# A change to a kernel

A Trainium2 kernel in raw Bass. Each change is traced through the code before it is run; then its result is given, and at the end why.

## The inputs

From the reference program:

~~~python
D_MODEL = 1024
BATCH = 1
SEQ = 128
DEPTH = 2
DEC_BATCH = 1
DEC_SEQ = 512
PAST_LEN = 128
GRID_W = 64
N_MIXERS = 2
N_MLA_LAYERS = (DEPTH + 1) // 2
N_NAT_LAYERS = DEPTH // 2
MLA_HEADS = 16
MLA_NOPE_DIM = 64
MLA_ROPE_DIM = 32
MLA_V_DIM = 64
MLA_Q_LORA = 384
MLA_KV_LORA = 256
MLA_IN_DIM = MLA_Q_LORA + MLA_KV_LORA + MLA_ROPE_DIM
MLA_SCALE = (MLA_NOPE_DIM + MLA_ROPE_DIM) ** -0.5
ROPE_THETA = 10000.0
NAT_HEADS = 16
NAT_HEAD_DIM = D_MODEL // NAT_HEADS
NAT_SCALE = NAT_HEAD_DIM ** -0.5
WIN_H = 8
WIN_W = 16
Q_COLS = WIN_W
K_COLS = 2 * WIN_W
N_COL_BLOCKS = GRID_W // Q_COLS
N_EXPERTS = 16
N_GROUPS = 4
EXPERTS_PER_GROUP = N_EXPERTS // N_GROUPS
TOPK_GROUPS = 1
TOP_K = 2
D_EXPERT = 256
Q_BLOCK = 128
NORM_EPS = 1e-6
NEG_INF = -1e30
kernel_name = 'hybrid_mla_natten_grouped_moe_diffusion_step'
~~~

The reference program's inputs, by name, type and shape:

~~~text
x_prompt: float32 [1, 128, 1024]
x_sample: float32 [1, 512, 1024]
cache_mla_ckv: float32 [1, 1, 128, 256]
cache_mla_krope: float32 [1, 1, 128, 32]
cache_nat_k: float32 [1, 1, 128, 16, 64]
cache_nat_v: float32 [1, 1, 128, 16, 64]
c: float32 [1, 1024]
c_ctx: float32 [1024]
w_ada: float32 [2, 1024, 6144]
b_ada: float32 [2, 6144]
norm_mix: float32 [2, 1024]
norm_ffn: float32 [2, 1024]
norm_final: float32 [1024]
mla_w_in: float32 [1, 1024, 672]
mla_q_norm: float32 [1, 384]
mla_w_uq: float32 [1, 384, 1536]
mla_kv_norm: float32 [1, 256]
mla_w_ukv: float32 [1, 256, 2048]
mla_w_o: float32 [1, 1024, 1024]
nat_w_qkv: float32 [1, 1024, 3072]
nat_rpb: float32 [1, 16, 15, 31]
nat_w_o: float32 [1, 1024, 1024]
w_router: float32 [1024, 16]
router_bias: float32 [16]
moe_w_gate: float32 [2, 16, 1024, 256]
moe_w_up: float32 [2, 16, 1024, 256]
moe_w_down: float32 [2, 16, 256, 1024]
~~~

## The kernel

This version passes the check below. Parts that the changes do not touch are left out, as marked.

~~~python
from contextlib import ExitStack
import numpy as np
import concourse.bass as bass
from concourse import mybir
F32 = mybir.dt.float32
I32 = mybir.dt.int32
U32 = mybir.dt.uint32
ALU = mybir.AluOpType
ACT = mybir.ActivationFunctionType
AXX = mybir.AxisListType.X
P = 128
D = 1024
KD = D // P
NT = 5
CTX = 4
TOK = NT * P
DEPTH = 2
# ... lines 18 to 21 left out
QL, KVL = 384, 256
# ... lines 23 to 25 left out
E, G4, DE = 16, 4, 256
EPS = 1e-6
NEG = -1e30
# ... lines 29 to 41 left out
C_ID, C_TRI, C_ONE = 0, 128, 256
# ... lines 43 to 52 left out
C_FREE = 1078
# ... lines 54 to 61 stand in the diff
    c[:, C_ID:C_ID + P] = np.eye(P)
    c[:, C_TRI:C_TRI + P] = p[:, None] < p[None, :]
    c[:, C_ONE:C_ONE + P] = 1.0
    qc, kc = p // ROWS, np.arange(LOCAL) // ROWS
# ... lines 66 to 68 left out
        at = C_MASK + n * LOCAL
# ... lines 70 to 91 left out
    k[:, K_IOTA:K_IOTA + P] = np.arange(1, P + 1)
    k[:, K_LT:K_LT + E * E] = (np.arange(E)[None, :] < np.arange(E)[:, None]).reshape(-1)
# ... lines 94 to 99 stand in the diff
        def sem(name):
            return ctx.enter_context(nc.semaphore(name))
        def sb(name, n, parts=P, dt=F32):
            return ctx.enter_context(nc.sbuf_tensor(name, [parts, n], dt))
        const = sb("const", NCONST)
        X = sb("resid", NT * D)
        W = sb("weights", 3 * 4096)
        HT = sb("ht", KD * TOK)
        R = sb("rows", 6 * D)
        BIG = sb("big", 20480)
# ... lines 110 to 114 left out
        latG = sb("latG", QL + KVL)
        st = sb("stats", 160)
        rt = sb("route", 1340 + 96)
        rti = sb("slot_of", 6 * NT, P, U32)
        rtx = sb("tiles", 40, 1, I32)
        wrt = sb("wrouter", KD * E)
        info = sb("info", 30)
        rbias = rt[:, 1420:1436]
        PS = ctx.enter_context(nc.psum_tensor("PS", [P, 8 * 512], F32))
        mod = modT[:, :].rearrange("p (x c k) -> p x c k", x=2, c=2)
        ident = const[:, C_ID:C_ID + P]
        ones = const[:, C_ONE:C_ONE + 1].to_broadcast([P, P])
        tri = const[:, C_TRI:C_TRI + P]
        def x_(t):
            return X[:, t * D:(t + 1) * D]
        def row(i):
            return R[:, i * D:(i + 1) * D]
# ... lines 132 to 136 left out
        def big(off, n, k=None):
            assert off + n <= 20480
            v = BIG[:, off:off + n]
            return v if k is None else v.rearrange("p (k n) -> p k n", k=k)
        def bank(b, n=512, at=0):
            return PS[:, b * 512 + at:b * 512 + at + n]
        hT = HT[:, :].rearrange("p (k t) -> p k t", k=KD)
        OT = hT
        HB = [big(7296 + i * D, D) for i in range(NT)]
        HM = [big(5120 + i * D, D) for i in range(NT)]
        tmpw = [big(13824 + i * 512, 512) for i in range(2)]
# ... lines 148 to 167 left out
        kcT = big(19456, 1024, KD)
        biasb = [R[:, i * 1152:(i + 1) * 1152].rearrange("p (v k) -> p v k", v=3) for i in range(4)]
        Pn = [[W[:, 4096 + (2 * i + j) * 384:4096 + (2 * i + j + 1) * 384] for j in range(2)] for i in range(3)]
        PTn = [W[:, 6400 + i * 896:6400 + (i + 1) * 896] for i in range(2)]
        gat = HB[0:2]
        gatT = big(11776, D, KD)
        sig = big(12800, DE)
        actv = big(13056, DE)
        actT = big(13312, DE, 2)
        yb = [big(13568 + i * D, D) for i in range(2)]
        grow = big(512, D)
        last_tok = big(1536, 15)
        moved_tok = big(1552, 13)
# ... lines 181 to 189 left out
        lgT = [big(7040 + i * P, P) for i in range(2)]
# ... lines 191 to 193 left out
        zero = big(3400, D)
        rk = big(0, NK)
# ... lines 196 to 201 stand in the diff
        gfin = HT[:, 4096:4096 + D]
        at_token = big(2304, NT * P)
        def part_at(l, t):
            at = (0, 2, 4, 6, (6, 0)[l])[t] * 512
            return PS[:, at:at + D]
        modD = nc.dram_tensor("modrows", [DEPTH, 2, 6 * D], F32).ap()
        toepD = nc.dram_tensor("toeplitz", [H, 2 * ROWS, TLEN], F32).ap()
        hD, xD = ([nc.dram_tensor(f"{n}rows{l}", [TOK + 2 * P, D], F32).ap() for l in range(DEPTH)] for n in "hx")
        s_const, s_x, s_vec, s_par, s_ck = (sem(n) for n in ("const_in", "x_in", "vec_in", "gains_and_router_in", "mlacache_in"))
# ... lines 211 to 215 left out
        n_sd, n_rs, n_ha, n_hd, n_tr, n_ta, n_td = (sem(f"norm_{n}") for n in (
            "sqrt", "rstd", "scaled", "h_dve", "transposed", "hT_act", "hT_dve"))
        n_st = sem("norm_stored")
        STORED = ("f0", "f1", "fin")
        def stored(norm):
            return 16 * NT * (2, 4, 5)[STORED.index(norm)]
        def upto(norm, tiles):
# ... lines 223 to 228 stand in the diff
            return STORED.index(norm) * NT + tiles
        x_rdy = sem("x_ready")
        r_ab = sem("rows_in")
        r_g = sem("gates_in")
        m_acc = sem("ada_sums_on_dve")
        m_mm, m_b, m_cp, m_st, m_tr, m_md = (sem(f"ada_{n}") for n in ("products", "bias_in", "rows", "stored", "transposed", "columns"))
        w_in = [sem(f"w_in{i}") for i in range(5)]
        w_half = sem("w_in3_second_half")
        g_mm, g_ea, g_ed = (sem(f"products_{x}") for x in ("done", "taken_act", "taken_dve"))
        AT_MM = {"win": 0, "uq": 10, "wo0": 42, "vproj": 52, "wo1": 62}
        AT_EA = {"win": 0, "uq": 5, "vproj": 21}
        AT_ED = {"win": 0, "uq": 5, "wo0": 21, "vproj": 31, "wo1": 32}
# ... lines 241 to 254 left out
        b_in = [sem(f"bias_in{i}") for i in range(4)]
        b_ok = sem("bias_masked")
        qk_mm, qk_ea = sem("qkT_done"), sem("qkT_act")
        kc_in, kc_tr, kc_ta = sem("natcache_in"), sem("kc_ko_transposed"), sem("kcT_kout_act")
# ... lines 259 to 265 stand in the diff
        e_gw, e_dw, e_gi, e_ys = ([[sem(f"moe{l}_{n}{i}") for i in range(2)] for l in range(DEPTH)] for n in (
            "gateup_in", "down_in", "rows_in", "y_stored"))
        e_tab, e_next = ([sem(f"moe{l}_{n}") for l in range(DEPTH)] for n in ("tables_ready", "last_tiles_moved"))
        c_in = [sem(f"x_back{t}") for t in range(NT)]
        e_sel = sem("last_slots_in_token_order")
        c_part, c_sum = sem("last_rows_in_token_order"), sem("x_summed")
        (e_tr, e_ta, e_td, e_gu, e_sg, e_ga, e_ac, e_at, e_ae, e_dn, e_gr, e_yd) = (
            [sem(f"moe{l}_{n}") for l in range(DEPTH)] for n in (
                "rowsT", "rowsT_act", "rowsT_dve", "gateup", "sigmoid", "silu", "acts", "actsT", "actsT_sbuf",
                "down", "gate_rows", "y_rows"))
# ... lines 276 to 278 left out
        LOADS = [[("ada", 0, j) for j in FRONT] + [("win", 0, 0), ("win", 0, 1), ("uq", 0, 0), ("uq", 0, 1), ("ukv", 0, 0)]
# ... lines 280 to 282 left out
        SLOTS_ = [[0, 1, 2, 3, 0, 1, 2, 0, 2] + [0, 1] * 4 + [0, 1] + [2] * 4,
# ... lines 284 to 298 left out
        def w_rank(g, n):
            every = SLOTS_[0] + SLOTS_[1]
# ... lines 301 to 318 left out
        def last_in(slot, g, n):
            every = [(i, x) for y in range(2) for i, x in zip(SLOTS_[y], LOADS[y])]
# ... lines 321 to 337 left out
        def rinv_spread(l, w):
            at = 108 + 2 * (w % 2)
            dst = spread_rinv[l][:, w % 2 * P:(w % 2 + 1) * P].rearrange("p (x n) -> p x n", x=2)
# ... lines 341 to 345 left out
        def _(sp):
# ... lines 347 to 376 left out
            for l in range(DEPTH):
# ... lines 378 to 385 left out
                if l == 1:
                    for h in range(4, H, 2):
                        sp.wait_ge(a_mx, 2 * NW + 10 * (h // 2 - 1))
# ... lines 389 to 395 stand in the diff
                    load_gu(3)
# ... lines 397 to 451 left out
        def _(pool):
            chain = [0]
            def link(ins):
                chain[0] += 1
                ins.then_inc(s_pool, 1)
                pool.wait_ge(s_pool, chain[0])
# ... lines 458 to 506 left out
            def rotate(src, dst, t, nh):
                cs, sn = (const[:, c + 16 * t:c + 16 * t + 16].rearrange("p (x i) -> p x i", x=2).unsqueeze(1).to_broadcast([P, nh, 2, 8])
                          for c in (C_COS, C_SIN))
                tm = [ropet[:, n, 0:nh] for n in range(4)]
# ... lines 511 to 517 left out
            def halves(v, nh):
# ... lines 519 to 525 left out
            pool.nop().then_inc(l_qr, 1)
            pool.wait_ge(g_ea, AT_EA["uq"] + 10)
            pool.wait_ge(g_ed, AT_ED["uq"] + 10)
            for t in range(4):
                v = q[:, t, :].rearrange("p (h n) -> p h n", h=H)[:, :, NOPE:QD].rearrange("p h (x f i) -> p h x f i", x=2, f=2)
                link(rotate(v, v, t, H))
# ... lines 532 to 537 stand in the diff
                pool.dma_start(nvc, a["natv"]).then_inc(kc_in, 16)
# ... lines 539 to 541 left out
                def bias_masks(h):
                    pool.wait_ge(b_in[h % 4], 48 * (h // 4 + 1) + 16)
                    for n, v in enumerate((0, 2)):
                        mask = const[:, C_MASK + n * LOCAL:C_MASK + (n + 1) * LOCAL]
                        b = biasb[h % 4][:, v, P:]
# ... lines 547 to 552 stand in the diff
                for j in range(2):
                    pool.wait_ge(g_ea, AT_EA["vproj"] + 9)
                    pool.wait_ge(g_ed, AT_ED["vproj"] + 1)
                    cols = slice(j * 512, (j + 1) * 512)
# ... lines 557 to 559 left out
                pool.dma_start(o["v"], nv[:, CTX, :]).then_inc(s_out, 16)
                for h in range(H):
                    bias_masks(h)
            pay = rt[:, 1290:1310]
            for l in range(DEPTH):
                if l == 1:
                    attention_1()
# ... lines 567 to 582 stand in the diff
                rows_of(tok_at[:, 2:3], 0)
                def add_rows(token, par):
                    pool.indirect_dma_start(xD[l], bass.IndirectOffsetOnAxis(ap=token.bitcast(U32), axis=0),
# ... lines 586 to 628 left out
        def _(pe):
            def transpose(dst, src, n=P):
                return pe.transpose(dst, src, const[0:n, C_ID:C_ID + n])
# ... lines 632 to 661 left out
            def mod_transpose(i):
                pe.wait_ge(m_cp, i + 1)
                if col_rank(i) >= 2:
# ... lines 665 to 702 stand in the diff
                pe.wait_ge(rr_m, (NT + 1) * l + t + 2)
                if t >= 2:
                    pe.wait_ge(rr_hot, 7 * l + t)
# ... lines 706 to 721 stand in the diff
                    ins = pe.matmul(bank(6, 2 * TILES), place[:, n, :], paid[:, n], start=(n == 0), stop=(n == 2 * NT - 1))
                ins.then_inc(rr_cnt, 1)
            def first_rows(l, tiles, halves=(0, 1)):
# ... lines 725 to 734 stand in the diff
                for t in range(NT):
                    ins = pe.matmul(bank(6, 1), hot[1][:, t, :], pay2[:, t:t + 1], start=(t == 0), stop=(t == NT - 1))
                ins.then_inc(rr_cnt, 1)
# ... lines 738 to 922 left out
            def out_projection(l):
                name = f"wo{l}"
# ... lines 925 to 970 stand in the diff
                    pe.wait_ge(e_gi[l][par], gi)
                    for c in range(KD):
                        ins = transpose(bank(3, P, c * P), gat[par][:, c * P:(c + 1) * P])
                    ins.then_inc(e_tr[l], 1)
# ... lines 975 to 1151 left out
        def _(act):
            chain = [0]
            def link(ins):
                chain[0] += 1
                ins.then_inc(s_act, 1)
                act.wait_ge(s_act, chain[0])
            def rms(s, t):
# ... lines 1159 to 1161 left out
                act.activation(sd[:, t:t + 1], ss[:, t:t + 1], ACT.Sqrt, scale=1.0 / D, bias=const[:, C_EPS:C_EPS + 1]).then_inc(n_sd, 1)
            def warm(func):
                act.activation(st[:, 140:141], const[:, C_EPS:C_EPS + 1], func)
            def f_stage(l):
                s = f"f{l}"
                def store(t):
# ... lines 1168 to 1206 stand in the diff
                        act.wait_ge(c_sum, NT + t + 1)
                        rms("fin", t)
                    if t >= 2:
                        v = t - 2
                        act.wait_ge(n_ha, plain("fin", v + 1))
                        act.dma_start(o["y"][v * P:(v + 1) * P, :], HB[v]).then_inc(n_st, 16)
                act.wait_ge(n_st, stored("fin"))
# ... lines 1214 to 1332 left out
            def moe(l):
                def rows_T(ready, b=3):
                    act.wait_ge(e_tr[l], ready)
                    act.activation(gatT[:, 0:4, :], bank(b).rearrange("p (c n) -> p c n", c=4), ACT.Copy).then_inc(e_ta[l], 1)
                def sigmoid(ready, free):
                    act.wait_ge(e_gu[l], ready)
                    if free is not None:
                        act.wait_ge(e_ga[l], free)
                    act.activation(sig, bank(0, DE), ACT.Sigmoid).then_inc(e_sg[l], 1)
                act.wait_ge(n_st, stored(f"f{l}"))
                rows_T(1, 4)
                for n in range(STAT):
                    sigmoid(n + 1, n or None)
                    rows_T(n + 2)
# ... lines 1347 to 1363 left out
            def v_out(u):
                act.wait_ge(g_mm, AT_MM["vproj"] + u + 1)
                t, j = WIN[u]
                act.activation(nv[:, t, j * 512:(j + 1) * 512], bank(4 + u % 2), ACT.Copy).then_inc(g_ea, 1)
            for t in range(NT + 1):
                if t < NT:
                    act.wait_ge(c_sum, t + 1)
# ... lines 1371 to 1377 stand in the diff
                    ins.then_inc(n_ta, 1)
# ... lines 1379 to 1383 left out
            act.activation(kcT[:, :, :], bank(0, D).rearrange("p (c n) -> p c n", c=KD), ACT.Copy).then_inc(kc_ta, 1)
            for n in range(16):
                act.wait_ge(qk_mm, n + 1)
                u = QK[n]
                dst = qT[:, u, :] if u < 8 else kT[:, u - 8, :]
# ... lines 1389 to 1412 left out
        def _(dve):
            chain = [0]
            def link(ins):
                chain[0] += 1
                ins.then_inc(s_dve, 1)
                dve.wait_ge(s_dve, chain[0])
            def tt(dst, x, y, op):
                return dve.tensor_tensor(dst, x, y, op)
            def rstd(s, t):
                i = NORMS.index(s)
                sd, rs = (st[:, n + 5 * i:n + 5 * i + 5] for n in (25, 50))
                dve.wait_ge(n_sd, upto(s, t + 1))
                dve.reciprocal(rs[:, t:t + 1], sd[:, t:t + 1]).then_inc(n_rs, 1)
            def norm_fin():
                i = NORMS.index("fin")
                rs = st[:, 50 + 5 * i:55 + 5 * i]
# ... lines 1429 to 1612 left out
            for w in range(NW + 2):
# ... lines 1614 to 1629 left out
                    o_out(0, w - 2)
# ... lines 1631 to 1640 stand in the diff
                    ins = dve.tensor_scalar(tok_at[:, r::2].bitcast(U32), toks[:, r:STAT:2], spare, 2048.0, ALU.min, ALU.add)
# ... lines 1642 to 1648 left out
            def f_stage(l):
                s = f"f{l}"
                i = NORMS.index(s)
# ... lines 1652 to 1670 stand in the diff
                    return dve.tensor_reduce(dst, src, AXX, op)
                def x_half(t, j):
                    u = 2 * t + j
                    dve.wait_ge(g_mm, AT_MM[f"wo{l}"] + u + 1)
# ... lines 1675 to 1782 stand in the diff
                w4 = wide.rearrange("p (e f) -> p e f", f=E)
                link(tt(w4, rk[:, K_LT:K_LT + E * E].rearrange("p (e f) -> p e f", f=E), ext.unsqueeze(1).to_broadcast([P, E, E]), ALU.mult))
# ... lines 1785 to 1790 stand in the diff
                link(tt(pos, pos, rank, ALU.add))
                link(tt(pos, pos, const[:, C_T128:C_T128 + E].unsqueeze(1).to_broadcast([P, NT, E]), ALU.add))
                for c in range(2):
                    link(tt(tm, oh[c], pos, ALU.mult))
# ... lines 1795 to 1821 left out
            def moe(l):
# ... lines 1823 to 1836 left out
                def gate_rows(token, first, second):
# ... lines 1838 to 1841 left out
                    dve.tensor_scalar(grow, row(4), rs_[:, 120:121], None, ALU.mult).then_inc(e_gr[l], 1)
                    dve.wait_ge(e_gr[l], second)
                    dve.scalar_tensor_tensor(out=grow, in0=row(5), scalar=rs_[:, 121:122], in1=grow, op0=ALU.mult, op1=ALU.add).then_inc(e_gr[l], 1)
                def y_out(ready, gates, par, free):
                    dve.wait_ge(e_dn[l], ready)
                    dve.wait_ge(e_gr[l], gates)
                    if free is not None:
# ... lines 1849 to 1855 stand in the diff
# ... lines 1856 to 1900 left out
            for t in range(NT + 1):
                if t < NT - 1:
                    x_sum(0, t + 1)
                if t < NT:
                    rstd("m1", t)
                    dve.wait_ge(n_rs, upto("m1", t + 1))
                    at = 50 + 5 * NORMS.index("m1") + t
                    dve.tensor_scalar(HM[t], x_(t), st[:, at:at + 1], None, ALU.mult).then_inc(n_ha, 1)
                if t == NT:
# ... lines 1910 to 1916 stand in the diff
                    ins.then_inc(n_td, 1)
# ... lines 1918 to 1995 left out
    ins = {n[3:]: nc.dram_tensor(n, v.shape, F32, kind="ExternalInput").ap() for n, v in arrays.items()}
# ... lines 1997 to 2004 left out
~~~

## The check

Each version is built for the chip and then run in the instruction-level simulator with its race detector on. The run must end, and the outputs must be finite and agree with the reference within bounds. A version can fail by a data race, a semaphore race, a deadlock, NaN or inf, wrong values, a read of memory that it has not written, or a refusal by the build. The simulator fills memory that was never written with NaN and refuses most reads of bytes that still belong to an earlier tile.

## Change 1, to the kernel above

~~~diff
--- before.py
+++ after.py
@@ -54,8 +54,8 @@
 C_SEL = 300
 C_PICK = 286
 NCONST = 1083
-K_IOTA, K_LT, K_STEP, K_BASE, K_FIRST = 0, 128, 384, 388, 404
-NK = 420
+K_IOTA, K_LT, K_STEP, K_BASE, K_FIRST, K_TIE = 0, 128, 384, 388, 404, 420
+NK = 436
 def constants():
     c = np.zeros((P, NCONST + NK), np.float32)
     p = np.arange(P)
@@ -94,6 +94,7 @@
     k[:, K_STEP:K_STEP + 4] = np.arange(1, NT) * P
     k[:, K_BASE:K_BASE + E] = P * (E - 1) - first_tile
     k[:, K_FIRST:K_FIRST + E] = E - np.arange(E)
+    k[:, K_TIE:K_TIE + 16] = (np.arange(4)[None, :] < np.arange(4)[:, None]).reshape(-1)
     return c
 def build(nc, a, o):
     with ExitStack() as ctx:
@@ -196,6 +197,9 @@
         hot = [big(at, NT * P).rearrange("p (t n) -> p t n", t=NT) for at in (512, 1152)]
         rs_ = big(1792, 128)
         pay2 = big(1920, NT)
+        f_rows, f_col = latG[0:32, 0:P], latG[:, 128:160].rearrange("p (c x k) -> p c x k", c=2, x=2)
+        wrf = latG[:, 160:416].rearrange("p (c k e) -> p c k e", c=2, e=E)
+        wsum, lbias = (latG[:, at:at + 2 * E].rearrange("p (c e) -> p c e", c=2) for at in (416, 448))
         upto_M = [rt[:, MZ:MZ + E]] + [big(6400 + t * E, E) for t in range(NT - 1)]
         GU = [big(2304, 4096), big(15616, 4096), W[:, 0:4096], W[:, 4096:8192], HT[:, 0:4096]]
         DN = [W[:, 8192:10240], W[:, 10240:12288], R[:, 0:2048], R[:, 2048:4096]]
@@ -223,6 +227,8 @@
             return NORMS.index(norm) * NT + tiles
         def hcol(norm, tiles):
             return upto(norm, tiles) + (3 if norm != "m0" else 0)
+        def turned(norm, halves):
+            return {"m0": 0, "f0": NT, "m1": 3 * NT, "f1": 4 * NT}[norm] + halves
         def plain(norm, tiles):
             return ("m0", "m1", "fin").index(norm) * NT + tiles
         def hrow(norm, tiles):
@@ -259,7 +265,8 @@
         ko_out = sem("kout_stored")
         vs_in = sem("v_shifted")
         rr_lt, rr_lc, rr_lg, rr_sg, rr_m, rr_cnt, rr_tot, rr_tab, rr_hot, rr_info = (sem(n) for n in (
-            "logitsT_parts", "logitsT_copied", "logits", "scores", "choice", "ranks", "choices_summed", "tile_table", "first_slots", "first_info"))
+            "logitsT_parts", "logitsT_copied", "logits", "scores", "choice", "ranks", "shift_logits_and_choices_summed", "tile_table", "first_slots", "first_info"))
+        rr_ls = sem("logits_scaled")
         u_in = [sem(f"expert_gateup_in{i}") for i in range(5)]
         d_in = [sem(f"expert_down_in{i}") for i in range(4)]
         DNS = (4, 4, 3, 3)
@@ -389,7 +396,7 @@
                         bias_in_head(h)
                         bias_in_head(h + 1)
                     sp.wait_ge(a_o, 2 * NW)
-                    sp.wait_ge(r_g, 32 * 3)
+                    sp.wait_ge(r_g, 96 + 64)
                     sp.wait_ge(r_ab, 80 * 2)
                     load_gu(0)
                     load_gu(1)
@@ -532,6 +539,12 @@
             pool.nop().then_inc(l_qr, 1)
             for i in range(4, 12):
                 mod_rows(i)
+            def router_in(l):
+                pool.wait_ge(m_st, 32 * 8 * (l + 1))
+                for c in range(2):
+                    at = ((l * 2 + c) * 48 + 24) * P
+                    pool.dma_start(latG[16 * c:16 * c + 16, 0:P], bass.AP(modD.tensor, at, [[P, 16], [1, P]])).then_inc(r_g, 16)
+            router_in(0)
             def attention_1():
                 pool.wait_ge(c_in[NT - 1], 16)
                 pool.dma_start(kcr, a["natk"]).then_inc(kc_in, 16)
@@ -547,6 +560,7 @@
                         pool.tensor_tensor(b, b, mask, ALU.add).then_inc(b_ok, 1)
                 for i in range(16, 24):
                     mod_rows(i)
+                router_in(1)
                 pool.wait_ge(kc_ta, 2)
                 pool.dma_start(o["k"], kout).then_inc(ko_out, 16)
                 pool.wait_ge(ko_out, 16)
@@ -567,16 +581,17 @@
                 s = f"f{l}"
                 pool.wait_ge(a_o, NW * (l + 1))
                 pool.wait_ge(m_st, 32 * 8 * (l + 1))
+                pool.wait_ge(r_g, 96 * l + 32)
                 gates_in(f"m{l}", l, 16)
                 rows_in(s, l, 24)
                 pool.dma_start(rk, a["const"][:, NCONST:]).then_inc(r_ab, 16)
-                pool.wait_ge(x_rdy, hrow(s, NT))
+                pool.wait_ge(x_rdy, 2 * hrow(s, NT))
                 gates_in(s, l, 40)
                 def rows_of(token, par):
                     pool.indirect_dma_start(gat[par], None, hD[l], bass.IndirectOffsetOnAxis(
                         ap=token.bitcast(U32), axis=0)).then_inc(e_gi[l][par], 16)
                 pool.wait_ge(n_st, stored(s))
-                pool.wait_ge(n_tr, upto(s, NT))
+                pool.wait_ge(n_tr, turned(s, 2 * NT))
                 pool.wait_ge(rr_info, 2 * l + 1)
                 rows_of(first_tok, 1)
                 pool.wait_ge(rr_info, 2 * l + 2)
@@ -665,38 +680,40 @@
                     pe.wait_ge(m_md, col_rank(i) - 1)
                 transpose(PS[:, mod_at(i):mod_at(i) + P], modrow[:, :]).then_inc(m_tr, 1)
             def x_transposes(s, t):
-                if s[0] == "f":
-                    pe.wait_ge(n_hd, 2 * hrow(s, t + 1) - 1)
-                else:
-                    pe.wait_ge(n_ha, plain(s, t + 1))
-                back = 1 if s[0] == "f" else 2
-                if t >= back:
-                    pe.wait_ge(n_ta, hcol(s, t + 1 - back))
-                    pe.wait_ge(n_td, hcol(s, t + 1 - back))
-                b = 0 if s[0] == "f" else 2 * (t % 2)
+                pe.wait_ge(n_ha, plain(s, t + 1))
+                if t >= 2:
+                    pe.wait_ge(n_ta, hcol(s, t - 1))
+                    pe.wait_ge(n_td, hcol(s, t - 1))
+                b = 2 * (t % 2)
                 for c in range(KD):
-                    if s[0] == "f" and c == 4:
-                        pe.wait_ge(n_hd, 2 * hrow(s, t + 1))
                     ins = transpose(bank(b, P, c * P), (HM if s == "m1" else HB)[t][:, c * P:(c + 1) * P])
+                ins.then_inc(n_tr, 1)
+            def row_transposes(l, t, j):
+                s = f"f{l}"
+                pe.wait_ge(x_rdy, 2 * hrow(s, t) + j + 1)
+                if t:
+                    pe.wait_ge(n_td if j else n_ta, hcol(s, t))
+                for c in range(4 * j, 4 * j + 4):
+                    ins = transpose(bank(0, P, c * P), x_(t)[:, c * P:(c + 1) * P])
                 ins.then_inc(n_tr, 1)
             def logit_parts(l, t):
                 s = f"f{l}"
                 pe.wait_ge(n_ta, hcol(s, t + 1))
                 pe.wait_ge(n_td, hcol(s, t + 1))
                 if t == 0:
-                    pe.wait_ge(s_par, 64)
+                    pe.wait_ge(rr_tot, 2 * l + 1)
                     pe.wait_ge(rr_m, (NT + 1) * l + 1)
                 at = 3 * 512 + t % 2 * P
                 for k in range(2):
                     for g in range(4):
                         n = 2 * g + k
-                        ins = pe.matmul(PS[32 * g:32 * g + E, at:at + P], wrt[:, n * E:(n + 1) * E], hT[:, n, t * P:(t + 1) * P],
+                        ins = pe.matmul(PS[32 * g:32 * g + E, at:at + P], wrf[:, t // CTX, n], hT[:, n, t * P:(t + 1) * P],
                                         start=(k == 0), stop=(k == 1))
                 ins.then_inc(rr_lt, 1)
             def logits(l, t):
                 pe.wait_ge(rr_lc, NT * l + t + 1)
                 if t:
-                    pe.wait_ge(rr_sg, NT * l + t)
+                    pe.wait_ge(rr_ls, NT * l + t)
                 pe.matmul(bank(6, E, t * E), lgT[t % 2], const[:, C_SEL:C_SEL + E], start=True, stop=True).then_inc(rr_lg, 1)
             M = [rt[:, MZ + t * E:MZ + (t + 1) * E] for t in range(NT)]
             def counts(l, t):
@@ -706,16 +723,17 @@
                 if 1 <= t < NT - 1:
                     pe.matmul(bank(7, E, t * E), ones, upto_M[t - 1], start=True, stop=False)
                 pe.matmul(bank(7, E, t * E), tri, M[t], start=(t == 0), stop=True).then_inc(rr_cnt, 1)
+            def router_columns(l):
+                pe.wait_ge(r_g, 96 * l + 32)
+                pe.transpose(bank(6, 32, 6 * E), f_rows, const[0:32, C_ID:C_ID + 32]).then_inc(rr_cnt, 1)
+            def shift_logits(l):
+                pe.wait_ge(rr_tot, 2 * l + 1)
+                pe.matmul(bank(6, 2 * E, 6 * E), ones, latG[:, 416:416 + 2 * E], start=True, stop=True).then_inc(rr_cnt, 1)
             def totals(l):
-                pe.wait_ge(rr_tot, l + 1)
+                pe.wait_ge(rr_tot, 2 * l + 2)
                 pe.matmul(bank(2, E, E), ones, upto_M[NT - 1], start=True, stop=True).then_inc(rr_cnt, 1)
             def sums_below(l):
                 pe.matmul(bank(7, E, (NT - 1) * E), ones, upto_M[NT - 2], start=True, stop=False)
-            def zeroed(l):
-                for b in range(2):
-                    pe.wait_ge(g_ed, AT_ED[f"wo{l}"] + 2 * NT - 1 + b)
-                    pe.matmul(bank(4 + b), ones, const[:, C_TRI:C_TRI + 1].to_broadcast([P, 512]), start=True, stop=False)
-                    first_rows(l, (0, 1), (b,))
             def tile_tables(l):
                 pe.wait_ge(rr_hot, 7 * l + 7)
                 for n in range(2 * NT):
@@ -725,10 +743,13 @@
                 for t in tiles:
                     pe.wait_ge(rr_hot, 7 * l + t + 1)
                     for b in halves:
+                        pe.wait_ge(n_hd, 2 * hrow(f"f{l}", t) + b + 1)
+                        if t == 0:
+                            pe.wait_ge(g_ed, AT_ED[f"wo{l}"] + 2 * NT - 1 + b)
                         for c in range(4):
                             k = 4 * b + c
                             ins = pe.matmul(bank(4 + b, P, c * P), HB[t][:, k * P:(k + 1) * P], hot[0][:, t, :],
-                                            start=False, stop=(t == NT - 1 and c == 3))
+                                            start=(t == 0 and c == 0), stop=(t == NT - 1 and c == 3))
                 return ins
             def first_tokens(l):
                 pe.wait_ge(rr_hot, 7 * l + 6)
@@ -925,46 +946,44 @@
                 s = f"f{l}"
                 w = [w_(w_wait(pe, name, 0, j), KD, 512) for j in range(2)]
                 pe.wait_ge(a_o, NW * (l + 1))
+                router_columns(l)
                 for t in range(NT):
                     for j in range(2):
                         u = 2 * t + j
                         if u >= 2:
                             pe.wait_ge(g_ed, AT_ED[name] + u - 1)
                         for k in range(KD):
-                            if u == 2 * NT - 2 and k == 4:
-                                x_transposes(s, t - 1)
-                            if u == 2 * NT - 1 and k == 2:
+                            if t and j == 0 and k == 4:
+                                row_transposes(l, t - 1, 0)
+                                row_transposes(l, t - 1, 1)
+                            if t and j == 1 and k == 2:
                                 logits(l, t - 1)
-                            if u == 2 * NT - 1 and k == 6:
+                            if t >= 2 and j == 1 and k == 6:
                                 counts(l, t - 2)
                             ins = pe.matmul(bank(4 + j), OT[:, k, t * P:(t + 1) * P], w[j][:, k, :], start=(k == 0), stop=(k == KD - 1))
                         ins.then_inc(g_mm, 1)
+                        if u == 0:
+                            shift_logits(l)
                         if j == 0 and t:
                             if l == 0:
                                 mod_transpose(11 + t)
-                            if t < NT - 1:
-                                x_transposes(s, t - 1)
-                            else:
-                                logit_parts(l, t - 1)
-                    if 1 <= t < NT - 1:
-                        logit_parts(l, t - 1)
-                    if 2 <= t < NT - 1:
-                        counts(l, t - 2)
-                    if 1 <= t < NT - 1:
-                        logits(l, t - 1)
+                            logit_parts(l, t - 1)
                     if l == 0 and t < 4:
                         ada(1, t)
-                zeroed(l)
-                x_transposes(s, NT - 1)
+                row_transposes(l, NT - 1, 0)
                 counts(l, NT - 2)
+                first_rows(l, (0,), (0,))
+                row_transposes(l, NT - 1, 1)
+                first_rows(l, (0,), (1,))
                 logit_parts(l, NT - 1)
+                first_rows(l, (1,))
                 logits(l, NT - 1)
                 first_rows(l, (2, NT - 2))
                 sums_below(l)
                 counts(l, NT - 1)
+                totals(l)
                 first_rows(l, (NT - 1,)).then_inc(e_tr[l], 1)
                 first_tokens(l)
-                totals(l)
             def moe(l):
                 trips = None
                 def rows_T(par, gi):
@@ -1168,39 +1187,31 @@
                     act.wait_ge(n_hd, 2 * hrow(s, t + 1))
                     act.dma_start(hD[l][t * P:(t + 1) * P, :], HB[t]).then_inc(n_st, 16)
                 def columns(t):
-                    act.wait_ge(n_tr, upto(s, t + 1))
+                    act.wait_ge(n_tr, turned(s, 2 * t + 1))
                     act.activation(hT[:, 0:4, t * P:(t + 1) * P], bank(0).rearrange("p (c n) -> p c n", c=4), ACT.Copy).then_inc(n_ta, 1)
                 def scores(t):
-                    act.wait_ge(rr_lg, NT * l + t + 1)
-                    act.activation(rt[:, t * E:(t + 1) * E], bank(6, E, t * E), ACT.Sigmoid).then_inc(rr_sg, 1)
+                    act.wait_ge(rr_ls, NT * l + t + 1)
+                    sc = rt[:, t * E:(t + 1) * E]
+                    act.activation(sc, sc, ACT.Sigmoid).then_inc(rr_sg, 1)
                 def parts(t):
                     act.wait_ge(rr_lt, NT * l + t + 1)
                     act.activation(lgT[t % 2], bank(3, P, t % 2 * P), ACT.Copy).then_inc(rr_lc, 1)
-                def columns_2(t):
-                    act.activation(hT[:, 4:8, t * P:(t + 1) * P], bank(1).rearrange("p (c n) -> p c n", c=4), ACT.Copy).then_inc(n_td, 1)
                 warm(ACT.Sqrt)
                 for t in range(NT):
                     if t:
+                        columns(t - 1)
                         store(t - 1)
-                        columns(t - 1)
-                        if t == NT - 1:
-                            columns_2(t - 1)
                         parts(t - 1)
-                        if t == NT - 1:
-                            scores(t - 1)
-                            warm(ACT.Sqrt)
-                    act.wait_ge(x_rdy, hrow(s, t + 1))
+                        scores(t - 1)
+                        warm(ACT.Sqrt)
+                    if t == NT - 1:
+                        columns(t)
+                    act.wait_ge(x_rdy, 2 * hrow(s, t + 1))
                     act.dma_start(xD[l][t * P:(t + 1) * P, :], x_(t)).then_inc(n_st, 16)
                     rms(s, t)
-                    if 1 <= t < NT - 1:
-                        scores(t - 1)
-                        warm(ACT.Sqrt)
-                warm(ACT.Sigmoid)
+                    warm(ACT.Sigmoid)
+                scores(NT - 1)
                 store(NT - 1)
-                columns(NT - 1)
-                columns_2(NT - 1)
-                parts(NT - 1)
-                scores(NT - 1)
             def norm_fin():
                 for t in range(NT + 2):
                     if t < NT:
@@ -1371,7 +1382,7 @@
                     rms("m1", t)
                 if t >= 1:
                     v = t - 1
-                    act.wait_ge(n_tr, upto("m1", v + 1))
+                    act.wait_ge(n_tr, turned("m1", v + 1))
                     for k in range(4):
                         ins = act.activation(hT[:, k, v * P:(v + 1) * P], bank(2 * (v % 2), P, k * P), ACT.Identity,
                                              scale=mod[:, 1, v // CTX, k:k + 1], bias=mod[:, 0, v // CTX, k:k + 1])
@@ -1631,10 +1642,10 @@
                 if w < NW:
                     rinv(0, w)
             def info_out(l):
-                dve.wait_ge(rr_cnt, 8 * l + 6)
+                dve.wait_ge(rr_cnt, 10 * l + 9)
                 dve.tensor_scalar(first_tok.bitcast(U32), bank(6, 1), const[:, C_SPARE:C_SPARE + 1], 2048.0, ALU.min, ALU.add).then_inc(rr_info, 1)
             def tables_out(l):
-                dve.wait_ge(rr_cnt, 8 * l + 8)
+                dve.wait_ge(rr_cnt, 10 * (l + 1))
                 toks, gates = bank(6, TILES), bank(6, TILES, TILES)
                 for r in range(2):
                     spare = const[:, C_SPARE + r:C_SPARE + r + 1]
@@ -1652,19 +1663,22 @@
                 rs = st[:, 50 + 5 * i:55 + 5 * i]
                 def v3(at, n=80, t=NT):
                     return rt[:, at:at + n].rearrange("p (t e) -> p t e", t=t)
-                sc, bi, ms, tm, pos = (v3(c) for c in (0, 80, 160, 560, 640))
+                sc, bi, tm, pos = (v3(c) for c in (0, 80, 560, 640))
                 oh = [v3(320), v3(400)]
                 M = v3(MZ)
-                hi, lo = rs_[:, 0:8], rs_[:, 8:16]
-                g_a, g_b, g_c, gm = (rs_[:, 16 + 4 * n:20 + 4 * n] for n in range(4))
-                key = rs_[:, 32:48]
+                two = rs_[:, 0:16].rearrange("p (g j) -> p g j", j=4)
+                behind = rt[:, 160:240].rearrange("p (t g j) -> p t g j", t=NT, j=4)
+                gm = rt[:, 240:260].rearrange("p (t g) -> p t g", t=NT)
+                even = rt[:, 720:784].rearrange("p (g i j) -> p g i j", g=G4, i=4)
+                ahead = rt[:, 784:912].rearrange("p (g i j) -> p g i j", g=G4, i=4)
+                g_a, key = rs_[:, 16:20], rs_[:, 20:24]
                 mx, km = rs_[:, 48:49], rs_[:, 49:50]
                 u2 = rs_[:, 50:60].rearrange("p (t e) -> p t e", t=NT)
                 sm = [rt[:, 920 + 5 * n:925 + 5 * n] for n in range(12)]
                 ext, base = (rt[:, 1000 + 16 * n:1016 + 16 * n] for n in range(2))
                 tx, cmp_, at = rt[0:1, 1100:1140], rt[0:1, 1140:1284], rt[:, 1290:1310]
                 wide = big(2048, 256)
-                first = rk[:, K_FIRST:K_FIRST + E]
+                first = rk[:, K_FIRST:K_FIRST + G4]
                 rank = bank(7, 80).rearrange("p (t e) -> p t e", t=NT)
                 total = bank(2, E, E)
                 def reduce(dst, src, op):
@@ -1675,108 +1689,121 @@
                     tt(tmpw[j], bank(4 + j), row(4 + t // CTX)[:, j * 512:(j + 1) * 512], ALU.mult).then_inc(g_ed, 1)
                     dve.wait_ge(g_ed, AT_ED[f"wo{l}"] + u + 1)
                     xs = x_(t)[:, j * 512:(j + 1) * 512]
-                    ins = tt(xs, xs, tmpw[j], ALU.add)
-                    if j == 1:
-                        ins.then_inc(x_rdy, 1)
+                    tt(xs, xs, tmpw[j], ALU.add).then_inc(x_rdy, 1)
+                def h_scaled(t, j):
+                    if j == 0:
+                        rstd(s, t)
+                        if t == 0:
+                            dve.wait_ge(r_ab, 80 * (l + 1))
+                        dve.wait_ge(n_rs, upto(s, t + 1))
+                    n = slice(j * 512, (j + 1) * 512)
+                    return dve.scalar_tensor_tensor(out=HB[t][:, n], in0=x_(t)[:, n], scalar=rs[:, t:t + 1], in1=row(t // CTX)[:, n],
+                                                    op0=ALU.mult, op1=ALU.mult)
+                def h_shifted(t, j):
+                    n = slice(j * 512, (j + 1) * 512)
+                    tt(HB[t][:, n], HB[t][:, n], row(2 + t // CTX)[:, n], ALU.add).then_inc(n_hd, 1)
                 def h_rows(t):
-                    rstd(s, t)
-                    if t == 0:
-                        dve.wait_ge(r_ab, 80 * (l + 1))
-                    dve.wait_ge(n_rs, upto(s, t + 1))
                     for j in range(2):
-                        n = slice(j * 512, (j + 1) * 512)
-                        link(dve.scalar_tensor_tensor(out=HB[t][:, n], in0=x_(t)[:, n], scalar=rs[:, t:t + 1], in1=row(t // CTX)[:, n],
-                                                      op0=ALU.mult, op1=ALU.mult))
-                        tt(HB[t][:, n], HB[t][:, n], row(2 + t // CTX)[:, n], ALU.add).then_inc(n_hd, 1)
+                        link(h_scaled(t, j))
+                        h_shifted(t, j)
                 def columns(t):
-                    dve.wait_ge(n_tr, upto(s, t + 1))
+                    dve.wait_ge(n_tr, turned(s, 2 * t + 2))
                     dve.tensor_copy(hT[:, 4:8, t * P:(t + 1) * P], bank(1).rearrange("p (c n) -> p c n", c=4)).then_inc(n_td, 1)
-                def groups(t):
+                def parts(t):
+                    dve.wait_ge(rr_lt, NT * l + t + 1)
+                    dve.tensor_copy(lgT[t % 2], bank(3, P, t % 2 * P)).then_inc(rr_lc, 1)
+                def logits_out(t):
+                    dve.wait_ge(rr_lg, NT * l + t + 1)
+                    dve.scalar_tensor_tensor(out=sc[:, t, :], in0=bank(6, E, t * E), scalar=rs[:, t:t + 1], in1=lbias[:, t // CTX],
+                                             op0=ALU.mult, op1=ALU.add).then_inc(rr_ls, 1)
+                def choose(t):
                     dve.wait_ge(rr_sg, NT * l + t + 1)
                     if t == 0:
                         dve.wait_ge(s_par, 64)
                     link(tt(bi[:, t, :], sc[:, t, :], rbias, ALU.add))
-                    b = bi[:, t, :].rearrange("p (g q j) -> p g q j", q=2, j=2)
-                    h4, l4 = (v.rearrange("p (g q) -> p g q", q=2) for v in (hi, lo))
-                    tt(h4, b[:, :, :, 0], b[:, :, :, 1], ALU.max)
-                    link(tt(l4, b[:, :, :, 0], b[:, :, :, 1], ALU.min))
-                    tt(g_a, h4[:, :, 0], h4[:, :, 1], ALU.max)
-                    tt(g_b, h4[:, :, 0], h4[:, :, 1], ALU.min)
-                    link(tt(g_c, l4[:, :, 0], l4[:, :, 1], ALU.max))
-                    link(tt(g_b, g_b, g_c, ALU.max))
-                    link(tt(g_a, g_a, g_b, ALU.add))
-                def first_max(dst, v, n, minus):
-                    link(reduce(mx, v, ALU.max))
-                    link(dve.scalar_tensor_tensor(out=key[:, 0:n], in0=v, scalar=mx, in1=first[:, 0:n], op0=ALU.is_equal, op1=ALU.mult))
-                    link(reduce(km, key[:, 0:n], ALU.max))
-                    if minus:
-                        link(dve.tensor_scalar(dst, first[:, 0:n], km, 1.0, ALU.is_equal, ALU.subtract))
-                    else:
-                        link(dve.tensor_scalar(dst, first[:, 0:n], km, None, ALU.is_equal))
-                def choose(t):
-                    first_max(gm, g_a, G4, True)
-                    m = ms[:, t, :]
-                    link(dve.scalar_tensor_tensor(out=m.rearrange("p (g j) -> p g j", j=4), in0=gm.unsqueeze(2).to_broadcast([P, G4, 4]), scalar=-NEG,
-                                                  in1=bi[:, t, :].rearrange("p (g j) -> p g j", j=4), op0=ALU.mult, op1=ALU.add))
-                    for c in range(2):
-                        first_max(oh[c][:, t, :], m, E, False)
-                        if c == 0:
-                            link(dve.scalar_tensor_tensor(out=m, in0=oh[0][:, t, :], scalar=3 * NEG, in1=m, op0=ALU.mult, op1=ALU.add))
-                    ins = tt(M[:, t, :], oh[0][:, t, :], oh[1][:, t, :], ALU.add)
-                    if t in (0, NT - 1):
+                    b = bi[:, t, :].rearrange("p (g j) -> p g j", j=4)
+                    other = b.unsqueeze(2).to_broadcast([P, G4, 4, 4])
+                    mine = b.unsqueeze(3).to_broadcast([P, G4, 4, 4])
+                    link(tt(even, other, mine, ALU.is_equal))
+                    tt(ahead[:, :, :, 0:4], other, mine, ALU.is_gt)
+                    link(tt(ahead[:, :, :, 4:8], even, rk[:, K_TIE:K_TIE + 16].rearrange("p (i j) -> p i j", j=4).unsqueeze(1).to_broadcast([P, G4, 4, 4]),
+                            ALU.mult))
+                    place_in = behind[:, t]
+                    link(reduce(place_in, ahead, ALU.add))
+                    link(dve.scalar_tensor_tensor(out=two, in0=place_in, scalar=2.0, in1=b, op0=ALU.is_lt, op1=ALU.mult))
+                    link(reduce(g_a, two, ALU.add))
+                    link(reduce(mx, g_a, ALU.max))
+                    link(dve.scalar_tensor_tensor(out=key, in0=g_a, scalar=mx, in1=first, op0=ALU.is_equal, op1=ALU.mult))
+                    link(reduce(km, key, ALU.max))
+                    link(dve.tensor_scalar(gm[:, t], first, km, None, ALU.is_equal))
+                    ins = dve.scalar_tensor_tensor(out=M[:, t, :].rearrange("p (g j) -> p g j", j=4), in0=place_in, scalar=2.0,
+                                                   in1=gm[:, t].unsqueeze(2).to_broadcast([P, G4, 4]), op0=ALU.is_lt, op1=ALU.mult)
+                    if t == 0:
                         ins.then_inc(rr_m, 1)
+                    elif t == NT - 1:
+                        ins.then_inc(rr_m, 1)
+                        dve.wait_ge(rr_m, (NT + 1) * (l + 1))
+                        tt(upto_M[t], upto_M[t - 1], M[:, t, :], ALU.add).then_inc(rr_tot, 1)
                     else:
                         link(ins)
                         tt(upto_M[t], upto_M[t - 1], M[:, t, :], ALU.add).then_inc(rr_m, 1)
                 def first_places(t):
-                    dve.wait_ge(rr_cnt, 8 * l + max(t + 1, 2))
+                    dve.wait_ge(rr_cnt, 10 * l + max(t + 3, 4))
                     link(dve.scalar_tensor_tensor(out=u2[:, t], in0=rank[:, t, 0:EXPERT[1] + 1:EXPERT[1]], scalar=1.0, in1=M[:, t, 0:EXPERT[1] + 1:EXPERT[1]], op0=ALU.add, op1=ALU.mult))
                     dve.tensor_scalar(hot[0][:, t, :], rk[:, K_IOTA:K_IOTA + P], u2[:, t, 0:1], None, ALU.is_equal).then_inc(rr_hot, 1)
                 dve.memset(bank(3, 2 * P), 0.0).then_inc(rr_m, 1)
-                dve.wait_ge(r_g, 32 * (2 * l + 1))
+                dve.wait_ge(rr_cnt, 10 * l + 1)
+                link(dve.tensor_copy(latG[:, 128:160], bank(6, 32, 6 * E)))
+                dve.wait_ge(s_par, 64)
+                router = wrt[:, :].rearrange("p (k e) -> p k e", e=E)
+                for c in range(2):
+                    tt(wrf[:, c], router, f_col[:, c, 1].unsqueeze(2).to_broadcast([P, KD, E]), ALU.mult)
+                    link(tt(latG[:, 0:P].rearrange("p (k e) -> p k e", e=E), router, f_col[:, c, 0].unsqueeze(2).to_broadcast([P, KD, E]), ALU.mult))
+                    link(reduce(wsum[:, c], latG[:, 0:P].rearrange("p (k e) -> p e k", e=E), ALU.add))
+                dve.nop().then_inc(rr_tot, 1)
+                dve.wait_ge(r_g, 96 * l + 64)
                 for t in range(NT):
+                    if t:
+                        columns(t - 1)
                     if t == NT - 1:
                         first_places(0)
                         first_places(1)
                     x_half(t, 0)
+                    if t == 0:
+                        dve.wait_ge(rr_cnt, 10 * l + 2)
+                        link(dve.tensor_copy(latG[:, 448:448 + 2 * E], bank(6, 2 * E, 6 * E)))
                     if t and l == 0:
                         mod_columns(11 + t)
-                    if 1 <= t < NT - 1:
-                        columns(t - 1)
-                    if t == NT - 1:
-                        groups(t - 1)
+                    if t:
+                        logits_out(t - 1)
                         choose(t - 1)
-                    x_half(t, 1)
                     if t == NT - 1:
                         first_places(2)
+                    x_half(t, 1)
                     if l == 0 and t < 4:
                         mod_copy(12 + t)
-                    h_rows(t)
-                    if 1 <= t < NT - 1:
-                        groups(t - 1)
-                        choose(t - 1)
-                first_places(NT - 2)
+                    if t < NT - 1:
+                        h_rows(t)
+                t = NT - 1
+                columns(t)
+                first_places(t - 1)
+                link(h_scaled(t, 0))
+                parts(t)
+                h_shifted(t, 0)
+                logits_out(t)
+                link(h_scaled(t, 1))
+                choose(t)
+                h_shifted(t, 1)
+                first_places(t)
                 dve.tensor_scalar(pay2, const[:, C_TOK:C_TOK + NT], 2048.0, None, ALU.subtract)
-                groups(NT - 1)
-                choose(NT - 1)
-                first_places(NT - 1)
                 for t in range(NT):
                     ins = dve.tensor_scalar(hot[1][:, t, :], rk[:, K_IOTA:K_IOTA + P], u2[:, t, 1:2], None, ALU.is_equal)
                 ins.then_inc(rr_hot, 1)
-                tt(upto_M[NT - 1], upto_M[NT - 2], M[:, NT - 1, :], ALU.add).then_inc(rr_tot, 1)
-                link(tt(tm, oh[0], sc, ALU.mult))
-                link(reduce(sm[4], tm, ALU.add))
-                link(tt(tm, oh[1], sc, ALU.mult))
-                link(reduce(sm[5], tm, ALU.add))
-                dve.wait_ge(n_st, stored(s))
-                dve.wait_ge(e_tr[l], 1)
-                dve.tensor_copy(gatT[:, 4:8, :], bank(5).rearrange("p (c n) -> p c n", c=4)).then_inc(e_td[l], 1)
-                info_out(l)
-                link(tt(sm[6], sm[4], sm[5], ALU.add))
-                link(dve.reciprocal(sm[7], sm[6]))
-                for c in range(2):
-                    tt(sm[10 + c], sm[4 + c], sm[7], ALU.mult)
-                dve.wait_ge(rr_cnt, 8 * l + 7)
+                every = gm.rearrange("p t g -> p (t g)").unsqueeze(2).to_broadcast([P, NT * G4, 4])
+                link(dve.scalar_tensor_tensor(out=rt[:, 320:400].rearrange("p (n j) -> p n j", j=4), in0=rt[:, 160:240].rearrange("p (n j) -> p n j", j=4),
+                                              scalar=1.0, in1=every, op0=ALU.is_lt, op1=ALU.mult))
+                link(tt(oh[1], M, oh[0], ALU.subtract))
+                dve.wait_ge(rr_cnt, 10 * l + 8)
                 w3 = wide[:, 0:E * 4].rearrange("p (e j) -> p e j", j=4)
                 link(tt(w3, total.unsqueeze(2).to_broadcast([P, E, 4]), rk[:, K_STEP:K_STEP + 4].unsqueeze(1).to_broadcast([P, E, 4]), ALU.is_gt))
                 link(reduce(ext, w3, ALU.add))
@@ -1785,6 +1812,17 @@
                 link(reduce(base, w4, ALU.add))
                 incl = rt[:, 1032:1048]
                 tt(incl, base, ext, ALU.add)
+                dve.wait_ge(e_tr[l], 1)
+                dve.tensor_copy(gatT[:, 4:8, :], bank(5).rearrange("p (c n) -> p c n", c=4)).then_inc(e_td[l], 1)
+                dve.wait_ge(n_st, stored(s))
+                info_out(l)
+                for c in range(2):
+                    link(tt(tm, oh[c], sc, ALU.mult))
+                    link(reduce(sm[4 + c], tm, ALU.add))
+                link(tt(sm[6], sm[4], sm[5], ALU.add))
+                link(dve.reciprocal(sm[7], sm[6]))
+                for c in range(2):
+                    tt(sm[10 + c], sm[4 + c], sm[7], ALU.mult)
                 link(dve.scalar_tensor_tensor(out=base, in0=base, scalar=float(P), in1=rk[:, K_BASE:K_BASE + E], op0=ALU.mult, op1=ALU.add))
                 link(dve.scalar_tensor_tensor(out=pos, in0=rank, scalar=float(P), in1=base.unsqueeze(1).to_broadcast([P, NT, E]),
                                               op0=ALU.is_ge, op1=ALU.mult))
@@ -1849,7 +1887,7 @@
                         dve.wait_ge(e_ys[l][par], free)
                     tt(yb[par][:, 0:512], bank(1), grow[:, 0:512], ALU.mult)
                     tt(yb[par][:, 512:], bank(2), grow[:, 512:], ALU.mult).then_inc(e_yd[l], 1)
-                dve.wait_ge(r_g, 32 * (2 * l + 2))
+                dve.wait_ge(r_g, 96 * (l + 1))
                 tables_out(l)
                 for n in range(STAT):
                     if n == 2:
@@ -1910,7 +1948,7 @@
                     v_out(1)
                 if t >= 1:
                     v = t - 1
-                    dve.wait_ge(n_tr, upto("m1", v + 1))
+                    dve.wait_ge(n_tr, turned("m1", v + 1))
                     for k in range(4, 8):
                         ins = dve.tensor_scalar(hT[:, k, v * P:(v + 1) * P], bank(2 * (v % 2) + 1, P, (k - 4) * P),
                                                 mod[:, 1, v // CTX, k:k + 1], mod[:, 0, v // CTX, k:k + 1], ALU.mult, ALU.add)
~~~

### Trace

1. The diff, in order.
   - Constants: K_TIE at 420, NK 420 to 436, so `rk = big(0, NK)` grows by 16 columns.
   - Views in latG: f_rows (0:128), f_col (128:160), wrf (160:416), wsum (416:448), lbias (448:480).
   - `turned` counts n_tr; `rr_ls` is new.
   - Pool: `router_in` loads latG on r_g; the r_g waits move to 96 per layer.
   - x_rdy becomes two per tile.
   - PE: raw-x transposes into banks 0 and 1, router_columns and shift_logits in bank 6, first_rows with its own start, totals moved earlier.
   - ACT: new order of columns, store, parts, scores.
   - DVE: logits_out, new choose, reordered tail with the gatT copy and the n_st wait in new places.
   - rr_cnt becomes 10 per layer, rr_tot 2 per layer.

2. Sizes. latG holds QL + KVL = 640 columns and the views end at 480. rk ends at 436, below the hot tiles at 512. Closed.

3. r_g. Per layer: router_in 32, gates m 32, gates f 32, which is 96. Layer 0 values are 32, 64, 96; layer 1 values are 128, 160, 192. The waits 96l+32, 96l+64, 96(l+1), and the SP's 96+64, match. Pool waits for 96l+32 before the next gates, so values do not mix. Closed.

4. Is latG[0:32, 0:128] free when router_in(0) writes it? Pool has already passed `g_ea ... "uq" + 10`, and those products follow the normalised query latents. DVE overwrites 0:128 as scratch only after `dve.wait_ge(rr_cnt, 10 * l + 1)`, which the transpose of f_rows increments. Closed on the printed lines.

5. rr_cnt. Issue order per layer: router_columns 1, shift_logits 2, counts(0..4) 3 to 7, totals 8, first_tokens 9, tile_tables 10. first_places waits for max(t+3, 4): t=0 for 4, t=2 for 5, t=4 for 7. The total read waits for 8, info_out for 9, tables_out for 10. All agree.

6. n_tr. m0 gives 5, f0 10, m1 5, f1 10, so the bases are 0, 5, 15, 20. `turned` returns exactly these.

7. Does the new order deadlock?
   - First trip: DVE forms wsum and increments rr_tot; PE runs u=0, then shift_logits; DVE takes x_half(0,0), then waits for rr_cnt 2. Satisfied.
   - t=1: PE at k=4 turns tile 0 (x_rdy 2 from t=0), then logit_parts(0) needs n_ta and n_td. ACT and DVE open t=1 with columns(0). Then rr_lt, parts, rr_lc, logits(0) at u=3, rr_ls, scores(0), rr_sg, choose(0). Satisfied.
   - t=4: DVE runs first_places(0) and (1) on rr_cnt 4, giving rr_hot 2; counts(2) at u=9 needs rr_hot 2 and rr_m 4; first_places(2) needs rr_cnt 5. Satisfied.
   - Tail: row_transposes(4,0) needs x_rdy 9; counts(3) needs rr_hot 3 and rr_m 5; row_transposes(4,1); logit_parts(4); DVE parts(4); logits(4); rr_ls; scores(4); choose(4); counts(4); totals; first_places(4); h_shifted(4,1) already issued; first_rows(4). No cycle shows.

8. Do PE and DVE meet in a PSUM bank? logits(t) waits for `rr_ls, NT * l + t`, after the read of t-1. sums_below follows first_rows(2,3), which needs rr_hot 4, so the read of bank 7 for tile 3 is over. first_rows into banks 4 and 5 waits for g_ed 9 and 10 at t=0. The Trainium skill's PSUM page says one first matmul with the start flag clears a whole bank's bits over its quadrants; `start=(t == 0 and c == 0)` does that once per bank and the later columns overwrite. Closed.

9. Algebra. The logits are rs·(x·(w·scale)) + shift·w; wrf carries x=1 of f_col as scale, wsum x=0 as shift, in the same shift, scale order as mod. lbias is the ones-sum over partitions of wsum. hT holds raw x, and rs[:, t] multiplies afterwards. In choose, place_in below 2 marks two per group, K_TIE breaks ties by lower index, and K_FIRST 0:4 ranks groups in descending order. Consistent.

10. The DVE tail moved a wait. Before: `dve.wait_ge(n_st, stored(s))`, `dve.wait_ge(e_tr[l], 1)`, then `dve.tensor_copy(gatT[:, 4:8, :], bank(5)...)`. After: `dve.wait_ge(e_tr[l], 1)`, the copy, and only then `dve.wait_ge(n_st, stored(s))`. What did that wait guard?
    - `gatT = big(11776, D, KD)`: gatT[:, 4:8] covers columns 12288 to 12799 of BIG.
    - `HB = [big(7296 + i * D, D) ...]`: HB[4] covers 11392 to 12415.
    - They overlap in 12288 to 12415.
    - ACT's store(4) is `act.dma_start(hD[l][t * P:(t + 1) * P, :], HB[t]).then_inc(n_st, 16)`, a DMA read of HB[4].

11. Does anything else order that DMA before the copy?
    - store(4) is issued after scores(4) and n_hd of tile 4. Its completion shows only in n_st.
    - e_tr 1 comes from PE's first_rows(4), needing rr_hot 5 and n_hd of tile 4. PE's own reads of HB[4] are therefore finished, but nothing there waits for n_st.
    - Between h_shifted(4,1) and the copy, DVE waits for rr_cnt 7, rr_cnt 8 and e_tr, all from PE, and its own links. None depends on n_st.
    - The DMA page of the Trainium skill says only the full completion increment shows that a transfer has landed, and gives about 2 µs of fixed cost.
    So the DVE write and the DMA read of 128 columns of HB[4] are unordered, in each layer.

12. ACT's half: the printed `act.wait_ge(n_st, stored(f"f{l}"))` precedes rows_T(1, 4), so gatT[:, 0:4], 11776 to 12287, is guarded. Only the DVE half is exposed.

13. Forecast: the counts, r_g and PE order hold. The fault is the copy into gatT issued before the wait on n_st, over HB[4] still being stored. The missing order holds on every schedule, and layer 0 meets it first, before any wrong value could reach an output. A data race is expected.

Verdict before the run: it fails with a data race (chance of passing: 4 in 100).

### Result

The version failed with a data race.

~~~text
RaceCondition: Single-core race (core 0)
WRITE(big) without proper synchronization with prior op READ(big) that updates norm_stored to 160, but this WRITE only waited on norm_stored >= 0. The prior op is SDMA packets on HWDGE queue of Activation (qActDynamicHW) engines 0,1,2,3,4,5,6,7,8,9,10,11,12,13,14,15 (#14 on engine 0).
Prior Instruction I-8447 : ACT DMACopy wait:S[norm_h_dve]>=10 out=[dt.float32@hrows0_set+524288:[[1024, 128], [1, 1024]]] in=[dt.float32@big_set+11392:[[20480, 128], [1, 1024]]] queue=qActDynamicHW mode=Copy oob_is_err=True cce_op=AluOpType.bypass single_packet=False ant_dge_precooked=True  update:S[norm_stored]+=16
Current Instruction I-10582 : DVE TensorCopy wait:S[moe0_rowsT]>=1 out=[dt.float32@big_set+12288:[[20480, 128], [1, 512]]] in=[dt.float32@PS_set+2560:[[4096, 128], [1, 512]]]  update:S[moe0_rowsT_dve]++1
~~~

## Trying a fix

Steps 10 to 12 of the trace found this fault. I-8447 is the store of `HB[4]` at `big` 11392; I-10582 is the DVE copy into `gatT[:, 4:8, :]` at 12288. The copy waits on `moe0_rowsT` only, while `norm_stored` must reach 160.

~~~diff
--- before.py
+++ after.py
@@ -1813,7 +1813,7 @@
                 incl = rt[:, 1032:1048]
                 tt(incl, base, ext, ALU.add)
+                dve.wait_ge(n_st, stored(s))
                 dve.wait_ge(e_tr[l], 1)
                 dve.tensor_copy(gatT[:, 4:8, :], bank(5).rearrange("p (c n) -> p c n", c=4)).then_inc(e_td[l], 1)
-                dve.wait_ge(n_st, stored(s))
                 info_out(l)
                 for c in range(2):
~~~

`stored("f0")` is 160, all ten stores of the layer, so the DMA read of `HB[4]` ends before the copy writes columns 12288 to 12415. The last store needs `scores(NT - 1)` and the last `n_hd`, both fed by DVE work before this tail, so no cycle arises. No count or space changes. The remaining risk is a second fault later in the run, in the MoE stage or in layer 1, that this race hid. Chance of passing: 83 in 100.

The patched version passed the check.

The run confirms that the wait on `n_st` ahead of the copy closes the race and that no second fault shows; it was not run on a chip. The patch cures the fault by restoring one order. It gives up the change's overlap of the copy with the last stores, and the rest of the new tail stays. The line `gatT = big(11776, D, KD)` is another place to mend, if columns of `BIG` clear of every `HB` tile still being stored are free at that time.

## Why change 1 failed

The rule comes from the message and from the Trainium skill's DMA page: only the full completion increment tells that a transfer is over. PE's `e_tr` proves PE's reads of `HB[4]`, not the DMA's. Before the change, `dve.wait_ge(n_st, stored(s))` stood ahead of the copy and supplied that order.

On a chip (not run) the same order is missing: an overwritten column would be stored into `hD` as a wrong row value. The intervening PE and DVE work makes a late read unlikely in time, but no line excludes it.

The trace in hindsight. The forecast was right, by the right cause. Steps 10 and 11 decided it: the overlap and the absence of any wait on `n_st` match the message. Step 12's account of ACT's half also holds, and the patched version keeps that wait. The counts in steps 3, 5 and 6 recompute: 96, 10 per layer, bases 0, 5, 15, 20. Step 3's reason covers only the first gates of a layer: for the second, the order comes through `x_rdy`, because DVE waits for `96 * l + 64` before its first `x_half`. Step 4 claims too much with "Closed on the printed lines": the earlier readers of latG stand in left-out lines. Step 9 rests on the left-out layout of modD. The failing result does not settle step 9 by itself; the patched version, which keeps those lines, passed, so the simulator found no fault there.

To carry over. When an access is moved ahead of a semaphore wait, work out its column ranges and those of every buffer whose DMA that wait covered; another engine's semaphore stands in for the DMA's completion only if that engine's increment is itself ordered after that completion.
